# Conditioned layer with recurrent and attention mixing and routed experts

A Trainium2 kernel in Tile, and a series of changes to it. Each change is traced through the code, then its result is given.

The kernel runs one layer over 256 tokens of width 2048: a mixing stage with a recurrent and an attention half, then 32 routed experts, two of them per pass. Weights stream from DRAM through single-slot ring tiles; `load` queues a transfer, `pump` starts it when a slot is free, and `drop` returns the slot. A loop over `units` splits mixing weights into high and low parts, issues three matmuls per product and steps the queued jobs and events, while `psA` banks are handed out by `pj`, `mx` and `hold`. `router_part` accumulates router logits in a held bank, after which tokens are gathered into 64 slots per expert, passed through gate, up and down matmuls and scattered back into `xr`, with a conditional fallback for overflow. Tile generates the semaphores from each tile's reads and writes and gives every tile its slot.

## The inputs

The reference program's inputs, by name, type and shape:

~~~text
x: float32 [1, 256, 2048]
c: float32 [1, 2048]
w_ada: float32 [1, 2048, 12288]
b_ada: float32 [1, 12288]
g_norm_mix: float32 [1, 2048]
w_in: float32 [1, 2048, 6216]
lb_logits: float32 [2, 1024]
g_rec_out: float32 [1, 1024]
g_att_out: float32 [1, 1024]
w_out: float32 [1, 2048, 2048]
g_norm_ffn: float32 [1, 2048]
w_router_group: float32 [1, 2048, 4]
b_router_group: float32 [1, 4]
w_router_expert: float32 [1, 2048, 32]
b_router_expert: float32 [1, 32]
w_expert_gate: float32 [1, 32, 2048, 512]
w_expert_up: float32 [1, 32, 2048, 512]
w_expert_down: float32 [1, 32, 512, 2048]
g_final: float32 [2048]
~~~

## The kernel

This version passes the check below. Parts that the changes do not touch are left out, as marked.

~~~python
from contextlib import ExitStack
import concourse.bass as bass
import concourse.tile as tile
from concourse import mybir
from concourse.bass import ds
from concourse._compat import with_exitstack
F32 = mybir.dt.float32
F32R = mybir.dt.float32r
I32 = mybir.dt.int32
AF = mybir.ActivationFunctionType
ALU = mybir.AluOpType
AX = mybir.AxisListType
PSUM = bass.MemoryType.PSUM
P = 128
D = 2048
S = 256
KD = D // P
IN_COLS = 6216
NE = 32
FE = 512
SLOTS = 64
CAP = SLOTS
EPS = 1e-6
FM = (11, 8, 9, 2, 0, 3, 1)
NADV = 2
RET, RETX = 12, 12
NRA, NRX, NRB, NRQ, NRC, NRE = 8, 2, 7, 0, 3, 8
NSP = 3
LAG = 1
TB = 2
ENG_A = ("EE", "DE", "DE", "DE")
ROW_ORDER = ((4,), (3,), (2,), (5,))
EV_LAG, EV_FIRST = 0, True
ENG_B = {2: "EE", 3: "EE", 4: "EE", 5: "EE"}
SUBS_A, SUBS_B, SUBS_C = (0, 1, 1), (0, 1), (0, 1)
PAIRS_0 = (0, 2, 4, 6, 8, 10)
PAIRS_1 = (0, 2, 3, 5, 6, 8)
ROWS_B = [1, 2] * 6 + [2, 2] * 6
ROWS_C = [1, 1, 2, 1, 1, 2, 1, 1] + [2, 1, 2, 1, 2, 1, 2, 1]
NEG = -1e30
MASKED = -1.6e38
TAKEN = -3.2e38
def bcast(ap, shape):
    return ap.to_broadcast(list(shape))
@with_exitstack
def layer_kernel(ctx: ExitStack, tc: tile.TileContext, x, c, w_ada, b_ada, g_norm_mix, w_in, lb_logits,
                 g_rec_out, g_att_out, w_out, g_norm_ffn, w_rg, b_rg, w_re, b_re, w_gate, w_up, w_down,
                 g_final, out, dbg=None):
    nc = tc.nc
    PE, DVE, ACT, POOL, SP = nc.tensor, nc.vector, nc.scalar, nc.gpsimd, nc.sync
# ... lines 51 to 62 left out
    cst = ctx.enter_context(tc.tile_pool(name="cst", bufs=1))
    def dump(name, ap):
        if dbg is not None and name in dbg:
            SP.dma_start(dbg[name], ap)
    jp = cst.tile([P, P], F32, name="jp")
    POOL.iota(jp, pattern=[[1, P]], base=0, channel_multiplier=-1, allow_small_or_imprecise_dtypes=True)
    pidx = cst.tile([P, 1], F32, name="pidx")
    POOL.iota(pidx, pattern=[[0, 1]], base=0, channel_multiplier=1, allow_small_or_imprecise_dtypes=True)
    ident = cst.tile([P, P], F32, name="ident")
    DVE.tensor_scalar(ident, jp, 0.0, None, op0=ALU.is_equal)
    later = jp
    DVE.tensor_scalar(later, jp, 0.0, None, op0=ALU.is_gt)
    first4 = cst.tile([P, P], F32, name="first4")
# ... lines 76 to 78 left out
    wr = cst.tile([P, KD, 36], F32, name="wr")
    brow = cst.tile([1, 36], F32, name="brow")
    sel4 = cst.tile([P, 4], F32, name="sel4")
# ... lines 82 to 84 left out
    ones = cst.tile([P, P], F32, name="ones")
    DVE.memset(ones, 1.0)
    iota_s = cst.tile([P, SLOTS], F32, name="iota_s")
    POOL.memset(iota_s, -2.0)
    POOL.iota(iota_s[:, :CAP], pattern=[[1, CAP]], base=0, channel_multiplier=0, allow_small_or_imprecise_dtypes=True)
    w4 = cst.tile([P, 4], F32, name="w4")
    POOL.iota(w4, pattern=[[-1, 4]], base=4, channel_multiplier=0, allow_small_or_imprecise_dtypes=True)
    w32 = cst.tile([P, NE], F32, name="w32")
    POOL.iota(w32, pattern=[[-1, NE]], base=NE, channel_multiplier=0, allow_small_or_imprecise_dtypes=True)
    mhalf = cst.tile([P, 8], F32, name="mhalf")
    DVE.memset(mhalf, -0.5)
    def rsqrt(o, i, scale):
        n = i.shape[-1]
        DVE.tensor_scalar(o, i, scale, EPS, op0=ALU.mult, op1=ALU.add)
        POOL.tensor_tensor(o, o, mhalf[:, :n], op=ALU.pow)
    ring_x = ExitStack()
    ring = ring_x.enter_context(tc.tile_pool(name="ring", bufs=1))
    free = {1024: [(ring, f"w{i}") for i in range(NRA)], 2048: []}
    loads = {1024: [], 2048: []}
    ready = {}
    def load(key, src, n=1024):
        loads[n].append((key, src))
    def pump():
        for n in (1024, 2048):
            while free[n] and loads[n] and (n == 1024 or not loads[1024]):
                key, src = loads[n].pop(0)
                pool, tag = free[n].pop(0)
                t = pool.tile([P, n], F32, name=tag, tag=tag)
# ... lines 113 to 119 left out
                ready[key] = (v, n, (pool, tag))
    def take(key):
        if key not in ready:
            pump()
        return ready[key][0]
    def drop(key):
        v, n, slot_ = ready.pop(key)
        if slot_[0] in guests:
            leave(slot_[0])
        else:
            free[n].append(slot_)
        pump()
    def ada_load(key, vec, k0, nk, c0, ncol):
        load(key, ada_pk[:, k0:k0 + nk, vec * D + c0:vec * D + c0 + ncol])
# ... lines 134 to 137 left out
    def unit(key, src, **kw):
        n = src.shape[1] // 2
        for half in range(2):
            load((*key, half), src[:, n * half:n * half + n, :])
            units.append(dict(key=(*key, half), half=half, **kw))
    def event(*ev):
        events.setdefault(max(len(units) - 1 - NSP + EV_LAG, 0), []).append(ev)
# ... lines 145 to 148 left out
    def w_unit(g, kq):
        unit(("w", g, kq), in_kp[:, 4 * kq:4 * kq + 4, g * 512:g * 512 + 512], kind="w", g=g, kq=kq)
    pairs = [(b_, q) for b_ in range(1, 4) for q in range(4)]
    def pair_load():
        b_, q = pairs.pop(0)
        for v in (SC1, SH1):
            for h in range(2):
                ada_load((v, b_, q, h), v, 4 * q + 2 * h, 2, 512 * b_, 512)
        event("a", b_, q)
# ... lines 158 to 166 left out
    def row_load():
        v, k = rows.pop(0)
        for h in range(2):
            ada_load((v, k, h), v, k, 1, 1024 * h, 1024)
        return v, k
    def row_event():
        event("u", *row_load())
    def bias_event(v):
        for h in range(2):
            load(("bias", v, h), b_ada[:, v * D + 1024 * h:v * D + 1024 * h + 1024])
        event("bias", v)
    for i, g in enumerate(order):
        if not i:
            unit(("ikw",), in_kp[:, :, 6144:6216], kind="k")
        for kq in (2, 3):
# ... lines 182 to 184 left out
    for part in (1, 0):
        for n in range(4):
            for kq in (2 * part, 2 * part + 1):
                unit(("o", n, kq), out_kp[:, 4 * kq:4 * kq + 4, 512 * n:512 * n + 512], kind="o", n=n, kq=kq,
                     part=part)
                if not part and n == 1 and not kq % 2:
                    if ENG_B[GT2] == "EE":
                        bias_event(GT2)
                for _ in range(ROWS_C[8 * (1 - part) + 2 * n + kq % 2]):
# ... lines 194 to 197 left out
    down_kp = w_down.rearrange("e (f p) d -> e p f d", p=P)
    for e0 in range(0, NE, 2):
        for e in (e0, e0 + 1):
            for kq in range(4):
                load(("gate", e, kq), gate_pk[e, :, kq], 2048)
                load(("up", e, kq), up_pk[e, :, kq], 2048)
        for n in range(4):
            for e in (e0, e0 + 1):
                load(("down", e, n), down_kp[e, :, :, 512 * n:512 * n + 512], 2048)
    load(("gf",), g_final.rearrange("(o d) -> o d", o=1), 2048)
    pre_x, mix_x, att_x, hgr_x = ExitStack(), ExitStack(), ExitStack(), ExitStack()
    big = pre_x.enter_context(tc.tile_pool(name="big", bufs=1))
    psA = pre_x.enter_context(tc.tile_pool(name="psA", bufs=1, space=PSUM))
    mixa = pre_x.enter_context(tc.tile_pool(name="mixa", bufs=1))
    mix = mix_x.enter_context(tc.tile_pool(name="mix", bufs=1))
    ringa_x, ringx_x, hl_x = ExitStack(), ExitStack(), ExitStack()
    hgr = hgr_x.enter_context(tc.tile_pool(name="hgr", bufs=1))
    ringx = ringx_x.enter_context(tc.tile_pool(name="ringx", bufs=1))
    hl = hl_x.enter_context(tc.tile_pool(name="hl", bufs=1))
    ringa = ringa_x.enter_context(tc.tile_pool(name="ringa", bufs=1))
    guests = {}
    free[1024] += [(ringx, f"z{i}") for i in range(NRB)] + [(ringa, f"y{i}") for i in range(NRX)]
    X = []
    for j, pool in enumerate((hl, big)):
        X.append([pool.tile([P, 8, S], F32R, name=f"{nm}{j}") for nm in ("hi", "lo")])
    def hi(k):
        return X[k // 8][0][:, k % 8, :]
    def lo(k):
        return X[k // 8][1][:, k % 8, :]
    T = [(mixa if g >= 8 else mix).tile([P, 1024], F32, name=f"T{g}") for g in range(12)]
    tok = [t_.rearrange("p (m e) -> p m e", m=2) for t_ in T]
    fea = [t_.rearrange("p (j s) -> p j s", j=4) for t_ in T]
    xT = [fea[7], fea[5], hgr.tile([P, 4, S], F32, name="ks", tag="ks"), hgr.tile([P, 4, S], F32, name="qp", tag="qp")]
    small = big.tile([80, P], F32, name="small")
    cin = big.tile([P, KD], F32, name="cin")
# ... lines 233 to 242 left out
    bc2 = big.tile([P, 3, KD], F32, name="bc2")
    def fcol(ap):
        return ap.rearrange("(n p r) -> p n r", p=P, r=4)
# ... lines 246 to 253 left out
    def pj():
        return psA.tile([P, 512], F32, name="pj", tag="pj", bufs=4)
    m_tags = [f"m{i}" for i in range(4)]
    def mx(name="mx"):
        m_tags.append(m_tags.pop(0))
        return psA.tile([P, 512], F32, name=name, tag=m_tags[-1], bufs=1)
    def hold(name):
        return psA.tile([P, 512], F32, name=name, tag=m_tags[0], bufs=1), m_tags.pop(0)
    cact = cst.tile([P, KD], F32, name="cact")
    ACT.activation(cact, cin, AF.Silu)
    crep = big.tile([P, KD, 32], F32, name="crep")
    DVE.tensor_copy(crep, bcast(cact[:, :, None], [P, KD, 32]))
    cols = big.tile([P, 80], F32, name="cols")
# ... lines 267 to 271 left out
    lbc = big.tile([P, 3, 8], F32, name="lbc")
# ... lines 273 to 280 left out
    ssq = big.tile([P, 2, 2], F32, name="ssq")
    rst = big.tile([P, 2], F32, name="rst")
# ... lines 283 to 302 left out
    A1 = big.tile([P, 2, KD], F32, name="A1")
    def halves(src, h_, l_):
        ACT.activation(h_, src, AF.Copy)
        DVE.tensor_tensor(l_, src, h_, op=ALU.subtract)
    def accumulate(ac, wt, k, on_dve):
        ck = cact[:, k:k + 1]
        if on_dve:
            DVE.scalar_tensor_tensor(ac, wt, ck, ac, op0=ALU.mult, op1=ALU.add)
        else:
            ACT.activation(wt, wt, AF.Copy, scale=ck)
            POOL.tensor_tensor(ac, ac, wt, op=ALU.add)
    def product(out_, quad, k, wt, first, last):
        PE.matmul(out_[32 * quad:32 * quad + 32], crep[:, k, :], wt, start=first, stop=last, skip_group_check=True,
                  tile_position=(0, 32 * quad))
    held, accs = {}, {}
    def gem(b_, q):
        for v in (SC1, SH1):
            eng = ENG_A[b_][v == SH1]
            if not q:
                if eng == "E":
                    held[v] = hold("ev")
                else:
                    accs[v] = big.tile([P, 512], F32, name="acc", tag=f"acc{v}", bufs=1)
# ... lines 326 to 336 left out
    def fold1(b_):
        t = mx()
        for v in range(2):
            if ENG_A[b_][v] == "E":
                vec_, rhs = big.tile([P, 512], F32, name="gs", tag="gs", bufs=1), first4[:, 0:1]
# ... lines 342 to 360 left out
    xor_i = big.tile([P, 32], I32, name="xor_i")
    col_i = big.tile([P, 32], I32, name="col_i")
# ... lines 363 to 365 left out
    lmask = big.tile([P, 5, 32], I32, name="lmask")
    dmask = big.tile([P, 32], F32, name="dmask")
    gt_f = big.tile([P, 32], F32, name="gt_f")
    lo_f = big.tile([P, 32], F32, name="lo_f")
# ... lines 370 to 376 left out
    cm = big.tile([P, P], F32, name="cm")
    DVE.tensor_scalar(cm, later, 2 * MASKED, -MASKED, op0=ALU.mult, op1=ALU.add)
    P_ = {}
    def retire(pool, n, then):
        keep = [s_ for s_ in free[1024] if s_[0] is not pool]
        guests[pool] = [n, then]
        gone = len(free[1024]) - len(keep)
        free[1024][:] = keep
        for _ in range(gone):
            leave(pool)
    def leave(pool):
        guests[pool][0] -= 1
        if not guests[pool][0]:
            guests[pool][1]()
    def after_a():
        assert not guests[ringa][0]
        ringa_x.close()
        hl_x.close()
        att = att_x.enter_context(tc.tile_pool(name="att", bufs=1))
        P_.update(hgr=hgr, att=att, sc=[att.tile([P, P * (m + 1)], F32, name=f"sc{m}") for m in range(2)],
                  ikA=att.tile([P, S], F32, name="ikA"), ikB=att.tile([P, S], F32, name="ikB"),
                  iwc=att.tile([P, 2, 8], F32, name="iwc"), iwr=att.tile([P, S], F32, name="iwr"))
        POOL.memset(P_["ikA"], 0.0)
        POOL.memset(P_["ikB"], 0.0)
# ... lines 401 to 403 left out
    def aq(h):
        return fea[8 + h // 4][:, h % 4, :]
    def cut(src, i):
        n = src.shape[1] * src.shape[2]
        wh, wl = (big.tile([P, 1024], F32R, name=nm, tag=nm, bufs=NSP)[:, :n].rearrange("p (a b) -> p a b", b=src.shape[2])
                  for nm in ("wh", "wl"))
        ACT.activation(wh, src, AF.Copy)
        u = units[i]
        subs = SUBS_C if u["kind"] == "o" else SUBS_A if u.get("kq", 2) < 2 else SUBS_B
        (POOL if subs[i % len(subs)] else DVE).tensor_tensor(wl, src, wh, op=ALU.subtract)
        return wh, wl
    def three_fm(bk, k, wh, wl, js, start, stop):
        for j in js:
            o, c_ = bk[j // 2][:, S * (j % 2):S * (j % 2) + S], slice(j * P, j * P + P)
            PE.matmul(o, wh[:, c_], hi(k), start=bool(start and j % 2 == 0), stop=False, skip_group_check=True)
            PE.matmul(o, wh[:, c_], lo(k), start=False, stop=False, skip_group_check=True)
            PE.matmul(o, wl[:, c_], hi(k), start=False, stop=bool(stop), skip_group_check=True)
    def three(ps, k, m, wh, wl, start, stop):
        ms = slice(m * P, m * P + P)
        PE.matmul(ps, hi(k)[:, ms], wh, start=bool(start), stop=False, skip_group_check=True)
        PE.matmul(ps, hi(k)[:, ms], wl, start=False, stop=False, skip_group_check=True)
        PE.matmul(ps, lo(k)[:, ms], wh, start=False, stop=bool(stop), skip_group_check=True)
    def index_keys(t):
        ikA, iwr = P_["ikA"], P_["iwr"]
        ACT.activation(iwr[64:72], t[64:72, :S], AF.Copy, scale=8 ** -0.5)
        DVE.tensor_copy(ikA[0:64], t[0:64, :S])
    def index_shift():
        ikA, ikB, iwr, iwc = (P_[n] for n in ("ikA", "ikB", "iwr", "iwc"))
        t = mx()
        PE.matmul(t[64:128, :S], ident[0:64, 0:64], ikA[0:64, :], start=True, stop=True)
        for m in range(2):
            PE.transpose(t[:, 256 + 8 * m:264 + 8 * m], iwr[64:72, m * P:m * P + P], ident[64:72, 64:72])
        DVE.tensor_copy(ikB[64:128], t[64:128, :S])
        DVE.tensor_copy(iwc, t[:, 256:272].rearrange("p (m h) -> p m h", h=8))
    def indexer(m):
        att, sc, ikA, ikB, iwc = (P_[n] for n in ("att", "sc", "ikA", "ikB", "iwc"))
        nk = P * (m + 1)
        for c2 in range(4):
            t = mx()
            rel = att.tile([P, 2, S], F32, name="rel", tag="ex", bufs=3)
# ... lines 444 to 456 left out
        for r in range(8):
            m8 = att.tile([P, 8], F32, name="m8", tag="m8", bufs=2)
# ... lines 459 to 464 left out
    def attention():
# ... lines 466 to 468 left out
        def logits(u):
            m, p = u
            nk = P * (m + 1)
            if p == 0:
                st[m] = [att.tile([P, 8], F32, name="asum", tag="asum", bufs=2),
                         att.tile([P, 8], F32, name="assq", tag="assq", bufs=2),
                         att.tile([P, 8, P], F32, name="ao", tag="ao", bufs=2)]
# ... lines 476 to 481 left out
            e = ex[u] = att.tile([P, 2, S], F32, name="ex", tag="ex", bufs=3)
            nm = att.tile([P, 2], F32, name="nm", tag="nm", bufs=2)
# ... lines 484 to 490 left out
        def turn(u):
            m, p = u
            t = mx()
            q = pt[u] = att.tile([P, 2, 2, P], F32, name="pt", tag="pt", bufs=3)
# ... lines 495 to 502 left out
        def pv(u):
            m, p = u
            t = mx()
            tv = t[:, :2 * P].rearrange("p (j d) -> p j d", j=2)
            for j in range(2):
                h = 2 * p + j
                for b in range(m + 1):
                    PE.matmul(tv[:, j, :], pt[u][:, j, b, :], av[:, b, P * (h // 4):P * (h // 4) + P],
                              start=b == 0, stop=b == m)
            DVE.tensor_copy(st[m][2][:, 2 * p:2 * p + 2, :], tv)
        def tail(m):
# ... lines 514 to 517 left out
            jk = att.tile([P, P], F32, name="jk", tag="jk", bufs=1)
# ... lines 519 to 548 left out
    AT = [t_.rearrange("p (a b) -> p a b", b=P) for t_ in T[2:4]]
    AX2 = [f_[:, :, P:S] for f_ in fea[0:2]]
    def hgrn(hf):
# ... lines 552 to 558 left out
        ks = hgr.tile([P, 4, S], F32, name="ks", tag="ks", bufs=1)
        qp = hgr.tile([P, 4, S], F32, name="qp", tag="qp", bufs=1)
        tot = hgr.tile([P, 1024], F32, name="tot", tag="tot", bufs=1)
        comb = hgr.tile([P, 8, 32], F32, name="comb", tag="comb", bufs=1)
# ... lines 563 to 565 left out
        def blocks(qq):
            t = mx()
            tv = t[:, :256].rearrange("p (a b) -> p a b", b=32)
            for j in range(4):
                for b in range(8):
                    w = b % 4
                    PE.matmul(tv[32 * w:32 * w + 32, 2 * j + b // 4, :], ks[:, j, 32 * b:32 * b + 32],
                              qq[:, j, 32 * b:32 * b + 32], start=True, stop=True, skip_group_check=True,
                              tile_position=(0, 32 * w))
            return tv
# ... lines 576 to 633 left out
    def hgrn_gate(hf):
        rg = tok[6 + hf]
        ACT.activation(rg, rg, AF.Silu)
        yield
    def hgrn_out(hf, m):
# ... lines 639 to 646 left out
        hsq = hgr.tile([P, 4], F32, name="hsq", tag="hsq", bufs=4)
        jk = hgr.tile([P, P], F32, name="jk", tag="jk", bufs=1)
        ho = hgr.tile([P, 4, P], F32, name="ho", tag="ho", bufs=2)
# ... lines 650 to 666 left out
    def job(name, gen, *needs):
        jobs.append((name, gen, needs))
    def advance(n=1):
        able = [j_ for j_ in jobs if all(x_ in ended for x_ in j_[2])]
        at = turn_[0]
        for j_ in (able[at % len(able):] + able[:at % len(able)])[:n] if able else ():
            turn_[0] += 1
            try:
                next(j_[1])
            except StopIteration:
                ended.add(j_[0])
                jobs.remove(j_)
    gb, pieces, banks = {}, {}, {}
    A2 = cst.tile([P, 2, KD], F32, name="A2c")
# ... lines 681 to 699 left out
    def gate(v, gs):
        for n in range(4):
            t, sl = mx(), slice(512 * n, 512 * n + 512)
            if gs is None:
                PE.matmul(t, ones, vec[v][:, sl], start=True, stop=True)
                ACT.activation(vec[v][:, sl], t, AF.Copy)
            else:
                PE.matmul(t, first4[32 * n:32 * n + 1], gs[32 * n:32 * n + 1], start=True, stop=True)
                DVE.tensor_tensor(vec[v][:, sl], t, vec[v][:, sl], op=ALU.add)
    gate_ready = []
    def gate_row():
        gate_ready.append(1)
        for n in range(4):
            t, sl = mx(), slice(512 * n, 512 * n + 512)
            PE.matmul(t, first4[0:1], vec[GT1][0:1, sl], start=True, stop=True)
            ACT.activation(vec[GT1][:, sl], t, AF.Copy)
    def bias(v):
        for n in range(4):
            t = mx()
            PE.matmul(t, first4[0:1], take(("bias", v, n // 2))[0:1, 512 * (n % 2):512 * (n % 2) + 512],
                      start=True, stop=True)
            ACT.activation(vec[v][:, 512 * n:512 * n + 512], t, AF.Copy)
            if n % 2:
                drop(("bias", v, n // 2))
    def vector_end(v):
        if ENG_B[v] != "EE":
            return None
        gs = big.tile([P, 512], F32, name="gs", tag="gs", bufs=1)
        bank_, tag = held.pop(v)
        ACT.activation(gs, bank_, AF.Copy)
        m_tags.insert(0, tag)
        return gs
    def use(v, gs):
        if v == GT1 and not gate_ready:
            soon(ev_at[0] + 2, use, v, gs)
            return
        (gate if v in (GT1, GT2) else columns)(v, gs)
    def sum_cb():
        t = mx()
        PE.matmul(t[:, 0:36], ones, cb, start=True, stop=True)
        DVE.tensor_copy(cb, t[:, 0:36])
    acc2 = big.tile([P, D], F32, name="acc2") if "D" in ENG_B[SC2] + ENG_B[SH2] else None
    wrA = big.tile([P, KD, 36], F32, name="wrA")
    cb = big.tile([P, 36], F32, name="cb")
    def row(v, k):
        if ENG_B[v] != "EE":
            ac = vec[v] if v in (GT1, GT2) else acc2
            if k == 0:
                POOL.memset(ac, 0.0)
                if v in (GT1, GT2):
                    SP.dma_start(ac[0:1], b_ada[:, v * D:v * D + D])
            for h in range(2):
                accumulate(ac[:, 1024 * h:1024 * h + 1024], take((v, k, h))[:, 0, :], k, ENG_B[v][h] == "D")
                drop((v, k, h))
            return
        if k == 0:
            held[v] = hold("ev")
        for h in range(2):
            wt = take((v, k, h))
            for j in range(2):
                product(held[v][0], 2 * h + j, k, wt[:, 0, 512 * j:512 * j + 512], k == 0, k == KD - 1)
        for h in range(2):
            drop((v, k, h))
    def happen(ev):
        if ev[0] == "a":
            gem(*ev[1:])
            if ev[2] == 3:
                soon(ev_at[0] + 1, fold1, ev[1])
        elif ev[0] == "bias":
            bias(ev[1])
        else:
            row(*ev[1:])
            if ev[2] == KD - 1 and ev[1] != GT2:
                soon(ev_at[0] + 2, use, ev[1], vector_end(ev[1]))
    def split(i):
        if i < len(units):
            pieces[i] = cut(take(units[i]["key"]), i)
            drop(units[i]["key"])
    deferred = {}
    ev_at = [0]
    def soon(i, f, *args):
        deferred.setdefault(i, []).append((f, args))
# ... lines 782 to 796 left out
    ss4 = big.tile([P, 2, 4], F32, name="ss4")
    def mixed_halves(part, g):
        src = fea[8 * part + g]
        h_, l_ = X[1 - part]
        sl = slice(4 * g, 4 * g + 4)
        halves(src, h_[:, sl], l_[:, sl])
    in_halves = set()
    def rec_halves():
        for g in range(2):
            if g not in in_halves and {("out", g, 0), ("out", g, 1)} <= ended:
                in_halves.add(g)
                mixed_halves(0, g)
    def open_x():
        att_x.close()
        ringx_x.close()
        xrp = ctx.enter_context(tc.tile_pool(name="xrp", bufs=1, side="right"))
        vec[GT1] = xrp.tile([P, D], F32, name="gt1b")
        free[1024] += [(xrp, f"q{j}") for j in range(NRQ)]
        SP.dma_start(vec[GT1][0:1], b_ada[:, GT1 * D:GT1 * D + D])
        X[0] = [xrp.tile([P, 8, S], F32R, name=nm) for nm in ("hi2", "lo2")]
        for g in range(2):
            mixed_halves(1, g)
        right.update(xrp=xrp, xr=xrp.tile([P, 2, D], F32, name="xr"))
        SP.dma_start(right["xr"], x_rows)
        soon(ev_at[0] + 4, gate_row)
    def open_router():
        hgr_x.close()
        mix_x.close()
        ex1 = ctx.enter_context(tc.tile_pool(name="ex1", bufs=1, side="right"))
        ringc = ctx.enter_context(tc.tile_pool(name="ringc", bufs=1, side="right"))
        vec[GT2] = ex1.tile([P, D], F32, name="gt2b")
        right.update(ex1=ex1, xp=ex1.tile([P, 2, KD, P], F32, name="xp"))
        free[2048] += [(ringc, f"x{j}") for j in range(NRC)]
        pump()
    def out_evac(part, n):
        sl = slice(512 * n, 512 * n + 512)
        xr = right["xr"]
        for m in range(2):
            if part:
                ACT.activation(tok[8 + n][:, m, :], banks["o"][m], AF.Copy)
                continue
            tmp = right["xrp"].tile([P, 512], F32, name="tmp", tag="tmp", bufs=TB)
            DVE.tensor_tensor(tmp, banks["o"][m], tok[8 + n][:, m, :], op=ALU.add)
            DVE.tensor_tensor(tmp, tmp, vec[GT1][:, sl], op=ALU.mult)
            xs = right["xp"][:, m, 4 * n:4 * n + 4, :]
            DVE.tensor_tensor(xs.rearrange("t r p -> t p r"), xr[:, m, sl].rearrange("t (p r) -> t p r", r=4),
                              tmp.rearrange("t (p r) -> t p r", r=4), op=ALU.add)
            ACT.activation(tmp, xs.rearrange("t r p -> t (r p)"), AF.Square, accum_out=ss4[:, m, n:n + 1])
    def router_part(n):
        xp, ht = right["xp"], right["ex1"].tile([P, 4, S], F32, name="h2t", tag="h2t", bufs=2)
        for b in range(2):
            t = mx()
            tv = t.rearrange("p (a s) -> p a s", a=2)
            for a in range(2):
                for m in range(2):
                    PE.transpose(tv[:, a, m * P:m * P + P], xp[:, m, 4 * n + 2 * b + a, :], ident)
            if b:
                DVE.tensor_copy(ht[:, 2:4, :], tv)
            else:
                ACT.activation(ht[:, 0:2, :], tv, AF.Copy)
        if not n:
            banks["r"] = hold("lg")[0]
        for r in range(4):
            k = 4 * n + r
            PE.matmul(banks["r"][:36, :S], wrA[:, k, :], ht[:, r, :], start=k == 0, stop=k == KD - 1)
        for m in range(2):
            sl = slice(512 * n, 512 * n + 512)
            ACT.activation(right["xr"][:, m, sl].rearrange("t (p r) -> t p r", r=4),
                           xp[:, m, 4 * n:4 * n + 4, :].rearrange("t r p -> t p r"), AF.Copy)
    def due(i):
        for f, args in deferred.pop(i, []):
            f(*args)
    def finish(i):
        ev_at[0] = i
        if i == retire_at:
            retire(ringa, NRX, lambda: None)
        for ev in events.get(i, []):
            happen(ev)
    right = {}
    first_o = [i for i, u in enumerate(units) if u["kind"] == "o"][0]
    x_at = [None]
    retire_at = [i for i, u in enumerate(units) if u["kind"] == "k"][0] - RET
    for i in range(NSP):
        split(i)
    for i, u in enumerate(units):
        if i == first_o - RETX:
            retire(ringx, NRB, lambda: None)
        if x_at[0] is None and "att" in ended and not guests.get(ringx, [1])[0]:
            x_at[0] = i
            open_x()
        if i >= first_o:
            rec_halves()
        if i == first_o:
            while "att" not in ended:
                advance(9)
            if x_at[0] is None:
                x_at[0] = i
                assert not guests[ringx][0]
                open_x()
        if u["kind"] == "k":
            half = u["half"]
            if not half:
                banks["k"] = pj()
            wh, wl = pieces.pop(i)
            t = banks["k"][:72, :S]
            for r in range(8):
                k = 8 * half + r
                PE.matmul(t, wh[:, r, :], hi(k), start=k == 0, stop=False)
                PE.matmul(t, wl[:, r, :], hi(k), start=False, stop=False)
                PE.matmul(t, wh[:, r, :], lo(k), start=False, stop=k == KD - 1)
            split(i + NSP)
            if half:
                after_a()
                index_keys(banks["k"])
                soon(i + 1, index_shift)
            due(i)
            finish(i)
            continue
        if u["kind"] == "w":
            first, last = u["kq"] != 3 and not u["half"], u["kq"] != 2 and u["half"]
            bk, k0 = "w", 4 * u["kq"] + 2 * u["half"]
        else:
            first, last = u["kq"] % 2 == 0 and not u["half"], u["kq"] % 2 and u["half"]
            bk, k0 = "o", (4 * u["kq"] + 2 * u["half"] + 8) % 16
            if not u["part"] and not u["n"] and first:
                while jobs:
                    advance(9)
# ... lines 924 to 927 left out
        if first:
            banks[bk] = [pj(), pj()]
        wh, wl = pieces.pop(i)
        fm = u.get("g") in FM
        for r in range(2):
            k, st_, sp_ = k0 + r, first and r == 0, last and r == 1
# ... lines 934 to 943 left out
        if last and bk == "w":
            g = u["g"]
            func = {0: AF.Silu, 1: AF.Silu, 2: AF.Sigmoid, 3: AF.Sigmoid}.get(g)
            for b in range(2):
                Tb = T[g][:, 512 * b:512 * b + 512]
                if u["kq"]:
                    DVE.tensor_tensor(Tb, banks["w"][b], Tb, op=ALU.add)
                    if func is not None and u["kq"] == 3:
                        ACT.activation(Tb, Tb, func)
                else:
                    ACT.activation(Tb, banks["w"][b], AF.Copy)
        split(i + NSP)
        if last and bk == "w" and u["kq"] == 3:
            soon(i + LAG, after_group, u["g"])
        due(i)
        if last and bk == "o":
            out_evac(u["part"], u["n"])
            if not u["part"]:
                soon(i + 2, router_part, u["n"])
        if EV_FIRST:
            finish(i)
        if bk == "o" or u["kq"] > 1:
            advance(NADV)
        if not EV_FIRST:
            finish(i)
    router_part(3)
    ex1, xp, xr, gt2b = right["ex1"], right["xp"], right["xr"], vec[GT2]
    rs2 = ex1.tile([P, 2], F32, name="rs2")
    DVE.tensor_reduce(rs2, ss4, axis=AX.X, op=ALU.add)
    rsqrt(rs2, rs2, 1.0 / D)
    for key in last_rows:
        row(*key)
    gate(GT2, vector_end(GT2))
    dump("x2", xr)
    dump("xp", xp)
    dump("A2", A2)
    dump("cb", cb)
    dump("wrA", wrA)
    def affine(o, i, k, on_act):
        if on_act:
            ACT.activation(o, i, AF.Identity, bias=A2[:, 1, k:k + 1], scale=A2[:, 0, k:k + 1])
        else:
            DVE.tensor_scalar(o, i, A2[:, 0, k:k + 1], A2[:, 1, k:k + 1], op0=ALU.mult, op1=ALU.add)
    lgs = ex1.tile([36, S], F32, name="lgs", tag="h2t", bufs=2)
    DVE.tensor_copy(lgs, banks["r"][:36, :S])
    t = mx()
    for m in range(2):
        PE.transpose(t[:, 64 * m:64 * m + 36], lgs[:, m * P:m * P + P], ident[:36, :36])
    el = ex1.tile([P, 2, 36], F32, name="el")
    for m in range(2):
        DVE.scalar_tensor_tensor(el[:, m], t[:, 64 * m:64 * m + 36], rs2[:, m:m + 1], cb, op0=ALU.mult, op1=ALU.add)
    dump("el", el)
    n_r = [0]
    def rt(*shape):
        n_r[0] += 1
        return ex1.tile([P, 2, *shape], F32, name=f"r{n_r[0]}")
    def first_max(vals, n, wts):
        v, q, w = rt(), rt(n), rt()
        DVE.tensor_reduce(v, vals, axis=AX.X, op=ALU.max)
        DVE.tensor_tensor(q, vals, bcast(v[:, :, None], [P, 2, n]), op=ALU.is_equal)
        DVE.tensor_tensor(q, q, bcast(wts[:, None, :], [P, 2, n]), op=ALU.mult)
        DVE.tensor_reduce(w, q, axis=AX.X, op=ALU.max)
        DVE.tensor_tensor(q, q, bcast(w[:, :, None], [P, 2, n]), op=ALU.is_equal)
        return v, q
    gl, ee = el[:, :, 0:4], el[:, :, 4:36]
    gmx, gsel = first_max(gl, 4, w4)
    gex, pg = rt(4), rt()
# ... lines 1011 to 1013 left out
    DVE.reciprocal(pg, pg)
    em = rt(NE)
    emv = em.rearrange("p m (g e) -> p m g e", g=4)
    DVE.tensor_tensor(emv, ee.rearrange("p m (g e) -> p m g e", g=4), bcast(gsel[:, :, :, None], [P, 2, 4, 8]),
                      op=ALU.mult)
    DVE.tensor_scalar(gsel, gsel, 1e38, -1e38, op0=ALU.mult, op1=ALU.add)
    DVE.tensor_tensor(emv, emv, bcast(gsel[:, :, :, None], [P, 2, 4, 8]), op=ALU.add)
    v1, s1 = first_max(em, NE, w32)
    DVE.scalar_tensor_tensor(em, s1, -2e38, em, op0=ALU.mult, op1=ALU.add)
    v2, s2 = first_max(em, NE, w32)
    c1, c2 = rt(), rt()
    DVE.tensor_tensor(c2, v2, v1, op=ALU.subtract)
# ... lines 1026 to 1029 left out
    DVE.tensor_tensor(c2, c2, c1, op=ALU.mult)
    sel, comb, slot = rt(NE), rt(NE), rt(NE)
    DVE.tensor_tensor(sel, s1, s2, op=ALU.add)
    DVE.tensor_tensor(s1, s1, bcast(c1[:, :, None], [P, 2, NE]), op=ALU.mult)
# ... lines 1034 to 1042 left out
    wov, ovn, flag = rt(NE), ex1.tile([P, 1], F32, name="ovn"), ex1.tile([1, 1], I32, name="flag")
# ... lines 1044 to 1053 left out
    ringb = ctx.enter_context(tc.tile_pool(name="ringb", bufs=1))
    ex2 = ctx.enter_context(tc.tile_pool(name="ex2", bufs=1))
    psB = ctx.enter_context(tc.tile_pool(name="psB", bufs=1, space=PSUM))
    free[2048] += [(ringb, f"v{i}") for i in range(NRE)]
    pump()
    def bank(tag, bufs):
        return psB.tile([P, 512], F32, name=tag, tag=tag, bufs=bufs)
    def gather(e0):
        G = ex2.tile([P, 2, P], F32, name="G", tag="G", bufs=2)
        Sg = ex2.tile([P, 2, P], F32, name="Sg", tag="Sg", bufs=2)
        for m in range(2):
            for j in range(2):
                e = e0 + j
                DVE.tensor_scalar(G[:, m, 64 * j:64 * j + 64], iota_s, slot[:, m, e:e + 1], rs2[:, m:m + 1],
                                  op0=ALU.is_equal, op1=ALU.mult)
                DVE.tensor_scalar(Sg[:, m, 64 * j:64 * j + 64], iota_s, slot[:, m, e:e + 1], comb[:, m, e:e + 1],
                                  op0=ALU.is_equal, op1=ALU.mult)
        XT = ex2.tile([P, KD, P], F32, name="XT", tag="XT", bufs=2)
        for kq in range(4):
            t = bank("ga" if kq % 2 else "tp", 1)
            tv = t.rearrange("p (k s) -> p k s", k=4)
            for r in range(4):
                for m in range(2):
                    PE.matmul(tv[:, r, :], xp[:, m, 4 * kq + r, :], G[:, m, :], start=m == 0, stop=m == 1)
            for r in range(4):
                affine(XT[:, 4 * kq + r, :], tv[:, r, :], 4 * kq + r, kq % 2)
        ST = ex2.tile([P, S], F32, name="ST", tag="ST", bufs=2)
        t = bank("ga", 1)
        for m in range(2):
            PE.transpose(t[:, m * P:m * P + P], Sg[:, m, :], ident)
        DVE.tensor_copy(ST, t[:, :S])
        return XT, ST
    def gate_up(e, j, XT):
        t = bank("gu", 2)
        for kq in range(4):
            wg, wu = take(("gate", e, kq)), take(("up", e, kq))
            for r in range(4):
                k = 4 * kq + r
                xk = XT[:, k, 64 * j:64 * j + 64]
                PE.matmul(t[0:64], xk, wg[:, r, :], start=k == 0, stop=k == KD - 1, skip_group_check=True,
                          tile_position=(0, 0))
                PE.matmul(t[64:128], xk, wu[:, r, :], start=k == 0, stop=k == KD - 1, skip_group_check=True,
                          tile_position=(0, 64))
            drop(("gate", e, kq))
            drop(("up", e, kq))
        gu = ex1.tile([P, 512], F32, name="gu", tag="h2t", bufs=2)
        ACT.activation(gu, t, AF.Copy)
        return gu
    def hidden(gu):
        t = bank("tp", 1)
        tv = t.rearrange("p (f s) -> p f s", f=4)
        for f in range(4):
            PE.transpose(tv[:, f, :], gu[:, f * P:f * P + P], ident)
        sg = ex2.tile([P, 4, 64], F32, name="sg", tag="sg", bufs=2)
        he = ex2.tile([P, 4, 64], F32, name="he", tag="he", bufs=4)
        ACT.activation(sg, tv[:, :, 0:64], AF.Silu)
        DVE.tensor_tensor(he, tv[:, :, 64:128], sg, op=ALU.mult)
        return he
    def down(e0, n, he):
        t = bank("dn", 2)
        wd = [take(("down", e0 + j, n)) for j in range(2)]
        for f in range(4):
            for j in range(2):
                PE.matmul(t[64 * j:64 * j + 64], he[j][:, f, :], wd[j][:, f, :], start=f == 0, stop=f == 3,
                          skip_group_check=True, tile_position=(0, 64 * j))
        for j in range(2):
            drop(("down", e0 + j, n))
        ye = right["xrp"].tile([P, 512], F32, name="ye", tag="tmp", bufs=TB)
        DVE.tensor_tensor(ye, t, gt2b[:, 512 * n:512 * n + 512], op=ALU.mult)
        return ye
    def scatter(n, ye, ST):
        sl = slice(512 * n, 512 * n + 512)
        for m in range(2):
            t = bank("st", 2)
            PE.matmul(t, ST[:, m * P:m * P + P], ye, start=True, stop=True)
            DVE.tensor_tensor(xr[:, m, sl], t, xr[:, m, sl], op=ALU.add)
    cur = gather(0)
    for e0 in range(0, NE, 2):
        XT, ST = cur
        gu = [gate_up(e0 + j, j, XT) for j in range(2)]
        he = [hidden(gu[0])]
        if e0 + 2 < NE:
            cur = gather(e0 + 2)
        he.append(hidden(gu[1]))
        prev = None
        for n in range(4):
            ye = down(e0, n, he)
            if prev is not None:
                scatter(n - 1, prev, ST)
            prev = ye
        scatter(3, prev, ST)
    take(("gf",))
    over = nc.values_load(flag, min_val=0, max_val=2 * S)
    with tc.If(over > 0):
        ecnt = ex2.tile([P, 1], F32, name="ecnt")
        DVE.memset(ecnt, float(NE))
        hT2 = []
        for m in range(2):
            xt = ex2.tile([P, KD, P], F32, name="XT", tag="XT", bufs=2)
            dg = ex2.tile([P, P], F32, name="dg", tag="G", bufs=2)
            DVE.tensor_scalar(dg, ident, rs2[:, m:m + 1], None, op0=ALU.mult)
            for kq in range(4):
                t = bank("ga", 1)
                tv = t.rearrange("p (k s) -> p k s", k=4)
                for r in range(4):
# ... lines 1159 to 1162 left out
        with tc.For_i(0, NE) as e:
            wc = ex2.tile([P, 2], F32, name="wc", tag="wc", bufs=1)
            oh = ex2.tile([P, NE], F32, name="oh", tag="oh", bufs=1)
            for m in range(2):
                DVE.scalar_tensor_tensor(oh, w32, ecnt, wov[:, m, :], op0=ALU.is_equal, op1=ALU.mult,
                                         accum_out=wc[:, m:m + 1])
            DVE.tensor_scalar(ecnt, ecnt, -1.0, None, op0=ALU.add)
            gb_ = [bank("gu", 2), bank("gu", 2)]
            ub_ = [bank("dn", 2), bank("dn", 2)]
            for kq in range(4):
                for src, bk, (pool, tag) in ((gate_pk, gb_, free[2048][0]), (up_pk, ub_, free[2048][1])):
                    wt = pool.tile([P, D], F32, name=tag, tag=tag).rearrange("p (a b) -> p a b", b=FE)
                    SP.dma_start(wt, src[ds(e, 1), :, kq].rearrange("o p k f -> p (o k) f"))
                    for m in range(2):
                        for r in range(4):
                            k = 4 * kq + r
                            PE.matmul(bk[m], hT2[m][:, k, :], wt[:, r, :], start=k == 0, stop=k == KD - 1)
            heT = []
            for m in range(2):
                sg = ex1.tile([P, 512], F32, name="gu", tag="h2t", bufs=2)
                ACT.activation(sg, gb_[m], AF.Silu)
                DVE.tensor_tensor(sg, ub_[m], sg, op=ALU.mult)
                t = bank("tp", 1)
                for f in range(4):
                    PE.transpose(t[:, f * P:f * P + P], sg[:, f * P:f * P + P], ident)
                he = right["xrp"].tile([P, 512], F32, name="ye", tag="tmp", bufs=TB)
                DVE.tensor_copy(he, t)
                heT.append(he)
            for n in range(4):
                sl = slice(512 * n, 512 * n + 512)
                wt = free[2048][2][0].tile([P, D], F32, name=free[2048][2][1], tag=free[2048][2][1]).rearrange("p (a b) -> p a b", b=512)
                SP.dma_start(wt, down_kp[ds(e, 1), :, :, sl].rearrange("o p f d -> p (o f) d"))
                for m in range(2):
                    t = bank("st", 2)
                    for f in range(4):
                        PE.matmul(t, heT[m][:, f * P:f * P + P], wt[:, f, :], start=f == 0, stop=f == 3)
                    ye = ex1.tile([P, 512], F32, name="gu", tag="h2t", bufs=2)
                    DVE.scalar_tensor_tensor(ye, t, wc[:, m:m + 1], gt2b[:, sl], op0=ALU.mult, op1=ALU.mult)
                    DVE.tensor_tensor(xr[:, m, sl], xr[:, m, sl], ye, op=ALU.add)
    gfb = take(("gf",))
    for n in range(4):
        t = bank("dn", 2)
        PE.matmul(t, first4[0:1], gfb[0:1, 512 * n:512 * n + 512], start=True, stop=True)
        ACT.activation(gfb[:, 512 * n:512 * n + 512], t, AF.Copy)
    ssf = ex2.tile([P, 2, 4], F32, name="ssf")
    rsf = ex2.tile([P, 2], F32, name="rsf")
    for m in range(2):
        for n in range(4):
            sl = slice(512 * n, 512 * n + 512)
            jk = right["xrp"].tile([P, 512], F32, name="jkf", tag="tmp", bufs=TB)
            ACT.activation(jk, xr[:, m, sl], AF.Square, accum_out=ssf[:, m, n:n + 1])
    DVE.tensor_reduce(rsf, ssf, axis=AX.X, op=ALU.add)
    rsqrt(rsf, rsf, 1.0 / D)
    for n in range(4):
        sl = slice(512 * n, 512 * n + 512)
        for m in range(2):
            DVE.scalar_tensor_tensor(xr[:, m, sl], xr[:, m, sl], rsf[:, m:m + 1], gfb[:, sl], op0=ALU.mult, op1=ALU.mult)
            SP.dma_start(out_rows[:, m, sl], xr[:, m, sl])
_INS = ['x', 'c', 'w_ada', 'b_ada', 'g_norm_mix', 'w_in', 'lb_logits', 'g_rec_out', 'g_att_out', 'w_out',
        'g_norm_ffn', 'w_router_group', 'b_router_group', 'w_router_expert', 'b_router_expert',
        'w_expert_gate', 'w_expert_up', 'w_expert_down', 'g_final']
_OUTS = [((1, S, D), 'float32')]
def kernel(**inputs):
# ... lines 1226 to 1230 left out
    for name in _INS:
        a = _np.ascontiguousarray(inputs[name])
        arrays[f"in_{name}_dram"] = a
        args.append(nc.dram_tensor(f"in_{name}_dram", a.shape, mybir.dt.from_np(a.dtype), kind="ExternalInput").ap())
    for i, (shape, dtype) in enumerate(_OUTS):
        dt = mybir.dt.from_np(_np.dtype(dtype))
        args.append(nc.dram_tensor(f"out_{i}_dram", shape, dt, kind="ExternalOutput").ap())
# ... lines 1238 to 1242 left out
~~~

## The check

Each version is built for the chip and then run in the instruction-level simulator with its race detector on. The run must end, and the outputs must be finite and agree with the reference within bounds. A version can fail by a data race (a PSUM bank conflict among them), a semaphore race, a deadlock, NaN or inf, wrong values, a read of memory that it has not written, or a refusal by the build. The simulator fills memory that was never written with NaN and refuses most reads of bytes that still belong to an earlier tile. Tile gives a tile its slot at its first write; tiles of one tag take their slots in the order in which the code first writes them, while other ready work may be reordered; a deadlock over slots is found when the kernel is built.

## Change 1, to the kernel above

~~~diff
--- before.py
+++ after.py
@@ -858,7 +858,9 @@
             banks["r"] = hold("lg")[0]
         for r in range(4):
             k = 4 * n + r
-            PE.matmul(banks["r"][:36, :S], wrA[:, k, :], ht[:, r, :], start=k == 0, stop=k == KD - 1)
+            for m in range(2):
+                PE.matmul(banks["r"][:, 64 * m:64 * m + 36], ht[:, r, m * P:m * P + P], wrA[:, k, :],
+                          start=k == 0 and m == 0, stop=k == KD - 1, skip_group_check=True)
         for m in range(2):
             sl = slice(512 * n, 512 * n + 512)
             ACT.activation(right["xr"][:, m, sl].rearrange("t (p r) -> t p r", r=4),
~~~

The router logits matmul in `router_part` swaps its operands, so each token half `m` accumulates tokens on partitions into `banks["r"][:, 64 * m:64 * m + 36]`, with `start` set only at `k == 0 and m == 0`. Two things are to be checked: whether one `start` serves both column groups of the bank, and whether the copy into `lgs` and its transposes read `banks["r"]` in the layout the matmuls write.

With `start=k == 0 and m == 0`, the first matmul of `router_part(0)` is the only one that starts. It writes all 128 partitions of `banks["r"]`, and the Trainium skill's PSUM page says that such a matmul clears the written-bits of the whole 2 KiB bank on the quadrants it writes. The `m == 1` matmul at `k == 0` therefore overwrites columns 64 to 99, and later values of `k` add. The groups use disjoint columns, so one `start` serves both.

`DVE.tensor_copy(lgs, banks["r"][:36, :S])` still reads 36 partitions by 256 columns. The matmuls wrote 72 of these; columns 36 to 63 and 100 to 255, 184 in all, were never written through this tile. `hold("lg")` takes its bank from `m_tags`, the tags `mx` hands out, so those columns still belong to an earlier `mx` tile and the read is refused.

Behind it lies a second fault: rows of `lgs` would be tokens 0 to 35, while the transposes expect router columns. A chip would route on wrong logits. The copy is met first because it feeds the transposes.

Verdict: it reads memory that it has not written, or goes out of bounds.

Result: the version read memory that it had not written, or went out of bounds.

~~~text
RuntimeError: Attempt to read data for psum tensor lg_5395 (id: 188) accessed memory that's potentially conflicting with
  - mx_5287 (line 259, id: 183)
~~~

## Change 2, to the kernel above

~~~diff
--- before.py
+++ after.py
@@ -23,16 +23,16 @@
 EPS = 1e-6
 FM = (11, 8, 9, 2, 0, 3, 1)
 NADV = 2
-RET, RETX = 12, 12
-NRA, NRX, NRB, NRQ, NRC, NRE = 8, 2, 7, 0, 3, 8
+RET, RETX = 12, 10
+NRA, NRX, NRB, NRQ, NRC, NRE = 8, 2, 5, 0, 3, 8
 NSP = 3
 LAG = 1
 TB = 2
 ENG_A = ("EE", "DE", "DE", "DE")
-ROW_ORDER = ((4,), (3,), (2,), (5,))
+ROW_ORDER = ((4, 2), (3,), (5,))
 EV_LAG, EV_FIRST = 0, True
-ENG_B = {2: "EE", 3: "EE", 4: "EE", 5: "EE"}
-SUBS_A, SUBS_B, SUBS_C = (0, 1, 1), (0, 1), (0, 1)
+ENG_B = {2: "EE", 3: "EE", 4: "DD", 5: "EE"}
+SUBS_A, SUBS_B, SUBS_C = (1,), (1,), (1,)
 PAIRS_0 = (0, 2, 4, 6, 8, 10)
 PAIRS_1 = (0, 2, 3, 5, 6, 8)
 ROWS_B = [1, 2] * 6 + [2, 2] * 6
@@ -201,10 +201,11 @@
             for kq in range(4):
                 load(("gate", e, kq), gate_pk[e, :, kq], 2048)
                 load(("up", e, kq), up_pk[e, :, kq], 2048)
+        if e0 == NE - 2:
+            load(("gf",), g_final.rearrange("(o d) -> o d", o=1), 2048)
         for n in range(4):
             for e in (e0, e0 + 1):
                 load(("down", e, n), down_kp[e, :, :, 512 * n:512 * n + 512], 2048)
-    load(("gf",), g_final.rearrange("(o d) -> o d", o=1), 2048)
     pre_x, mix_x, att_x, hgr_x = ExitStack(), ExitStack(), ExitStack(), ExitStack()
     big = pre_x.enter_context(tc.tile_pool(name="big", bufs=1))
     psA = pre_x.enter_context(tc.tile_pool(name="psA", bufs=1, space=PSUM))
@@ -738,7 +739,7 @@
         t = mx()
         PE.matmul(t[:, 0:36], ones, cb, start=True, stop=True)
         DVE.tensor_copy(cb, t[:, 0:36])
-    acc2 = big.tile([P, D], F32, name="acc2") if "D" in ENG_B[SC2] + ENG_B[SH2] else None
+    acc2 = hgr.tile([P, D], F32, name="acc2") if "D" in ENG_B[SC2] + ENG_B[SH2] else None
     wrA = big.tile([P, KD, 36], F32, name="wrA")
     cb = big.tile([P, 36], F32, name="cb")
     def row(v, k):
@@ -858,7 +859,9 @@
             banks["r"] = hold("lg")[0]
         for r in range(4):
             k = 4 * n + r
-            PE.matmul(banks["r"][:36, :S], wrA[:, k, :], ht[:, r, :], start=k == 0, stop=k == KD - 1)
+            for m in range(2):
+                PE.matmul(banks["r"][:, 64 * m:64 * m + 36], ht[:, r, m * P:m * P + P], wrA[:, k, :],
+                          start=k == 0 and m == 0, stop=k == KD - 1, skip_group_check=True)
         for m in range(2):
             sl = slice(512 * n, 512 * n + 512)
             ACT.activation(right["xr"][:, m, sl].rearrange("t (p r) -> t p r", r=4),
@@ -1127,6 +1130,12 @@
             t = bank("st", 2)
             PE.matmul(t, ST[:, m * P:m * P + P], ye, start=True, stop=True)
             DVE.tensor_tensor(xr[:, m, sl], t, xr[:, m, sl], op=ALU.add)
+    ssf = ex2.tile([P, 2, 4], F32, name="ssf")
+    rsf = ex2.tile([P, 2], F32, name="rsf")
+    def squares(n):
+        for m in range(2):
+            jk = right["xrp"].tile([P, 512], F32, name="jkf", tag="tmp", bufs=TB)
+            ACT.activation(jk, xr[:, m, 512 * n:512 * n + 512], AF.Square, accum_out=ssf[:, m, n:n + 1])
     cur = gather(0)
     for e0 in range(0, NE, 2):
         XT, ST = cur
@@ -1134,15 +1143,21 @@
         he = [hidden(gu[0])]
         if e0 + 2 < NE:
             cur = gather(e0 + 2)
+        else:
+            gfb = take(("gf",))
+            for n in range(4):
+                t = bank("dn", 2)
+                PE.matmul(t, first4[0:1], gfb[0:1, 512 * n:512 * n + 512], start=True, stop=True)
+                ACT.activation(gfb[:, 512 * n:512 * n + 512], t, AF.Copy)
         he.append(hidden(gu[1]))
         prev = None
-        for n in range(4):
-            ye = down(e0, n, he)
+        for n in range(5):
+            ye = down(e0, n, he) if n < 4 else None
             if prev is not None:
                 scatter(n - 1, prev, ST)
+                if e0 + 2 == NE:
+                    squares(n - 1)
             prev = ye
-        scatter(3, prev, ST)
-    take(("gf",))
     over = nc.values_load(flag, min_val=0, max_val=2 * S)
     with tc.If(over > 0):
         ecnt = ex2.tile([P, 1], F32, name="ecnt")
@@ -1199,18 +1214,8 @@
                     ye = ex1.tile([P, 512], F32, name="gu", tag="h2t", bufs=2)
                     DVE.scalar_tensor_tensor(ye, t, wc[:, m:m + 1], gt2b[:, sl], op0=ALU.mult, op1=ALU.mult)
                     DVE.tensor_tensor(xr[:, m, sl], xr[:, m, sl], ye, op=ALU.add)
-    gfb = take(("gf",))
-    for n in range(4):
-        t = bank("dn", 2)
-        PE.matmul(t, first4[0:1], gfb[0:1, 512 * n:512 * n + 512], start=True, stop=True)
-        ACT.activation(gfb[:, 512 * n:512 * n + 512], t, AF.Copy)
-    ssf = ex2.tile([P, 2, 4], F32, name="ssf")
-    rsf = ex2.tile([P, 2], F32, name="rsf")
-    for m in range(2):
         for n in range(4):
-            sl = slice(512 * n, 512 * n + 512)
-            jk = right["xrp"].tile([P, 512], F32, name="jkf", tag="tmp", bufs=TB)
-            ACT.activation(jk, xr[:, m, sl], AF.Square, accum_out=ssf[:, m, n:n + 1])
+            squares(n)
     DVE.tensor_reduce(rsf, ssf, axis=AX.X, op=ALU.add)
     rsqrt(rsf, rsf, 1.0 / D)
     for n in range(4):
~~~

The change retunes ring sizes, row order and engine choices, moves `acc2` to `hgr`, swaps the router matmul's operands, and moves the `gf` broadcast and final squares into the last expert pair. Two things are to be checked: whether `acc2` is last read before `open_router` closes `hgr_x`, and whether the copy into `lgs` reads `banks["r"]` in the layout `router_part` writes.

`ENG_B` gives `"DD"` to vector 4 alone. If 4 is `SC2` or `SH2`, whose values are among the lines left out, its rows are the ones `row` adds into `acc2`. `ROW_ORDER` puts it in the first group, `(4, 2)`, which makes 32 rows; `ROWS_B`, whose use is left out, sums to 42, and `ROWS_C`, used in the output-projection loop, to 22. If `ROWS_B` is spent before that loop, the accumulation ends ahead of the output units, and `xp`, which `open_router` allocates after `hgr_x.close()`, serves part 0 of those units.

`router_part` now writes `banks["r"][:, 64 * m:64 * m + 36]`: 128 token partitions, columns 0 to 35 and 64 to 99. The consumer is unchanged: `DVE.tensor_copy(lgs, banks["r"][:36, :S])` reads columns 0 to 255 of partitions 0 to 35. Of these 256 columns, 184 have no write through this tile. Its bank came from `m_tags` through `hold("lg")`, and `mx` used that tag before, so the copy reads an earlier `mx` tile's bytes and is refused.

The 72 written columns are also in the wrong layout, since the transposes want router columns on the partitions of `lgs`. A chip would compute wrong logits; the copy precedes the transposes, so its read is met first.

Verdict: it reads memory that it has not written, or goes out of bounds.

Result: the version read memory that it had not written, or went out of bounds.

~~~text
RuntimeError: Attempt to read data for psum tensor lg_5362 (id: 187) accessed memory that's potentially conflicting with
  - mx_5254 (line 260, id: 182)
~~~

## Change 3, to the kernel above

This one passes the check and is taken as given; later changes start from it.

~~~diff
--- before.py
+++ after.py
@@ -201,10 +201,11 @@
             for kq in range(4):
                 load(("gate", e, kq), gate_pk[e, :, kq], 2048)
                 load(("up", e, kq), up_pk[e, :, kq], 2048)
+        if e0 == NE - 2:
+            load(("gf",), g_final.rearrange("(o d) -> o d", o=1), 2048)
         for n in range(4):
             for e in (e0, e0 + 1):
                 load(("down", e, n), down_kp[e, :, :, 512 * n:512 * n + 512], 2048)
-    load(("gf",), g_final.rearrange("(o d) -> o d", o=1), 2048)
     pre_x, mix_x, att_x, hgr_x = ExitStack(), ExitStack(), ExitStack(), ExitStack()
     big = pre_x.enter_context(tc.tile_pool(name="big", bufs=1))
     psA = pre_x.enter_context(tc.tile_pool(name="psA", bufs=1, space=PSUM))
@@ -858,7 +859,9 @@
             banks["r"] = hold("lg")[0]
         for r in range(4):
             k = 4 * n + r
-            PE.matmul(banks["r"][:36, :S], wrA[:, k, :], ht[:, r, :], start=k == 0, stop=k == KD - 1)
+            for m in range(2):
+                PE.matmul(banks["r"][:, 64 * m:64 * m + 36], ht[:, r, m * P:m * P + P], wrA[:, k, :],
+                          start=k == 0 and m == 0, stop=k == KD - 1, skip_group_check=True)
         for m in range(2):
             sl = slice(512 * n, 512 * n + 512)
             ACT.activation(right["xr"][:, m, sl].rearrange("t (p r) -> t p r", r=4),
@@ -984,14 +987,9 @@
             ACT.activation(o, i, AF.Identity, bias=A2[:, 1, k:k + 1], scale=A2[:, 0, k:k + 1])
         else:
             DVE.tensor_scalar(o, i, A2[:, 0, k:k + 1], A2[:, 1, k:k + 1], op0=ALU.mult, op1=ALU.add)
-    lgs = ex1.tile([36, S], F32, name="lgs", tag="h2t", bufs=2)
-    DVE.tensor_copy(lgs, banks["r"][:36, :S])
-    t = mx()
-    for m in range(2):
-        PE.transpose(t[:, 64 * m:64 * m + 36], lgs[:, m * P:m * P + P], ident[:36, :36])
     el = ex1.tile([P, 2, 36], F32, name="el")
     for m in range(2):
-        DVE.scalar_tensor_tensor(el[:, m], t[:, 64 * m:64 * m + 36], rs2[:, m:m + 1], cb, op0=ALU.mult, op1=ALU.add)
+        DVE.scalar_tensor_tensor(el[:, m], banks["r"][:, 64 * m:64 * m + 36], rs2[:, m:m + 1], cb, op0=ALU.mult, op1=ALU.add)
     dump("el", el)
     n_r = [0]
     def rt(*shape):
@@ -1127,6 +1125,12 @@
             t = bank("st", 2)
             PE.matmul(t, ST[:, m * P:m * P + P], ye, start=True, stop=True)
             DVE.tensor_tensor(xr[:, m, sl], t, xr[:, m, sl], op=ALU.add)
+    ssf = ex2.tile([P, 2, 4], F32, name="ssf")
+    rsf = ex2.tile([P, 2], F32, name="rsf")
+    def squares(n):
+        for m in range(2):
+            jk = right["xrp"].tile([P, 512], F32, name="jkf", tag="tmp", bufs=TB)
+            ACT.activation(jk, xr[:, m, 512 * n:512 * n + 512], AF.Square, accum_out=ssf[:, m, n:n + 1])
     cur = gather(0)
     for e0 in range(0, NE, 2):
         XT, ST = cur
@@ -1134,15 +1138,21 @@
         he = [hidden(gu[0])]
         if e0 + 2 < NE:
             cur = gather(e0 + 2)
+        else:
+            gfb = take(("gf",))
+            for n in range(4):
+                t = bank("dn", 2)
+                PE.matmul(t, first4[0:1], gfb[0:1, 512 * n:512 * n + 512], start=True, stop=True)
+                ACT.activation(gfb[:, 512 * n:512 * n + 512], t, AF.Copy)
         he.append(hidden(gu[1]))
         prev = None
-        for n in range(4):
-            ye = down(e0, n, he)
+        for n in range(5):
+            ye = down(e0, n, he) if n < 4 else None
             if prev is not None:
                 scatter(n - 1, prev, ST)
+                if e0 + 2 == NE:
+                    squares(n - 1)
             prev = ye
-        scatter(3, prev, ST)
-    take(("gf",))
     over = nc.values_load(flag, min_val=0, max_val=2 * S)
     with tc.If(over > 0):
         ecnt = ex2.tile([P, 1], F32, name="ecnt")
@@ -1199,18 +1209,8 @@
                     ye = ex1.tile([P, 512], F32, name="gu", tag="h2t", bufs=2)
                     DVE.scalar_tensor_tensor(ye, t, wc[:, m:m + 1], gt2b[:, sl], op0=ALU.mult, op1=ALU.mult)
                     DVE.tensor_tensor(xr[:, m, sl], xr[:, m, sl], ye, op=ALU.add)
-    gfb = take(("gf",))
-    for n in range(4):
-        t = bank("dn", 2)
-        PE.matmul(t, first4[0:1], gfb[0:1, 512 * n:512 * n + 512], start=True, stop=True)
-        ACT.activation(gfb[:, 512 * n:512 * n + 512], t, AF.Copy)
-    ssf = ex2.tile([P, 2, 4], F32, name="ssf")
-    rsf = ex2.tile([P, 2], F32, name="rsf")
-    for m in range(2):
         for n in range(4):
-            sl = slice(512 * n, 512 * n + 512)
-            jk = right["xrp"].tile([P, 512], F32, name="jkf", tag="tmp", bufs=TB)
-            ACT.activation(jk, xr[:, m, sl], AF.Square, accum_out=ssf[:, m, n:n + 1])
+            squares(n)
     DVE.tensor_reduce(rsf, ssf, axis=AX.X, op=ALU.add)
     rsqrt(rsf, rsf, 1.0 / D)
     for n in range(4):
~~~

## Change 4, on top of change 3

~~~diff
--- before.py
+++ after.py
@@ -859,9 +859,7 @@
             banks["r"] = hold("lg")[0]
         for r in range(4):
             k = 4 * n + r
-            for m in range(2):
-                PE.matmul(banks["r"][:, 64 * m:64 * m + 36], ht[:, r, m * P:m * P + P], wrA[:, k, :],
-                          start=k == 0 and m == 0, stop=k == KD - 1, skip_group_check=True)
+            PE.matmul(banks["r"][:36, :S], wrA[:, k, :], ht[:, r, :], start=k == 0, stop=k == KD - 1)
         for m in range(2):
             sl = slice(512 * n, 512 * n + 512)
             ACT.activation(right["xr"][:, m, sl].rearrange("t (p r) -> t p r", r=4),
~~~

The matmul in `router_part` goes back to accumulating logits with the 36 router columns on partitions, in `banks["r"][:36, :S]`, while the rest of the kernel stays. Two things are to be checked: whether the `el` loop finds token `m * P + p`'s logits at partition `p` of `banks["r"][:, 64 * m:64 * m + 36]`, and whether every partition of `banks["r"]` that loop reads has been written.

`PE.matmul(banks["r"][:36, :S], wrA[:, k, :], ht[:, r, :], ...)` has `wrA` stationary, so output partitions are the 36 router columns and the 256 free columns are tokens. Partition `p`, column `64 * m + j`, holds router column `p` of token `64 * m + j`. The `el` loop takes that element as router column `j` of token `m * P + p`: at `p` = 5, `m` = 1, `j` = 0 it wants column 0 of token 133 and finds column 5 of token 64. The layout is transposed.

The loop reads `banks["r"][:, 64 * m:64 * m + 36]`, all 128 partitions. The matmuls write partitions 0 to 35, which leaves 92, from 36 to 127, without a write through this tile. `hold("lg")` took the bank by a tag from `m_tags` that `mx` tiles used before, so those partitions still carry an earlier `mx` tile's bytes.

The first `DVE.scalar_tensor_tensor`, at `m` = 0, reads them and is refused before any wrong-layout value reaches `el`. A chip would be harmed too, with stale bytes on 92 partitions and transposed logits on the rest.

Verdict: it reads memory that it has not written, or goes out of bounds.

Result: the version read memory that it had not written, or went out of bounds.

~~~text
RuntimeError: Attempt to read data for psum tensor lg_5395 (id: 188) accessed memory that's potentially conflicting with
  - mx_5287 (line 260, id: 183)
~~~
